# A change to a kernel

A Trainium2 kernel in raw Bass. Each change is traced through the code before it is run; then its result is given, and at the end why.

## The inputs

From the reference program:

~~~python
D_MODEL = 1024
BATCH = 1
SEQ = 1024
DEPTH = 2
GRID_W = 64
Q_BLOCK = 128
HEAD_DIM = 64
EPS = 1e-6
ROPE_THETA = 10000.0
A_HEADS = 8
A_KV_HEADS = 2
A_GROUPS = A_HEADS // A_KV_HEADS
A_Q = A_HEADS * HEAD_DIM
A_KV = A_KV_HEADS * HEAD_DIM
A_OUT = A_Q
B_HEADS = 8
B_NOPE = 64
B_ROPE = 32
B_V = 64
B_Q_LORA = 256
B_KV_LORA = 128
B_OUT = B_HEADS * B_V
C_HEADS = 16
C_KV_HEADS = 4
C_GROUPS = C_HEADS // C_KV_HEADS
C_Q = C_HEADS * HEAD_DIM
C_KV = C_KV_HEADS * HEAD_DIM
WINDOW = 128
EVEN_IN = A_Q + 2 * A_KV + A_OUT + B_Q_LORA + B_KV_LORA + B_ROPE + B_OUT
EVEN_MIX = A_OUT + B_OUT
ODD_IN = C_Q + 2 * C_KV + C_Q
ODD_MIX = C_Q
N_EVEN = (DEPTH + 1) // 2
N_ODD = DEPTH // 2
DEPTH_2 = 1
CHUNK = 64
D_MIX = D_MODEL
D_LRU = D_MIX // 2
LRU_BLOCKS = 8
LRU_BLOCK = D_LRU // LRU_BLOCKS
CONV_WIDTH = 4
LRU_C = 8.0
GLA_HEADS = 4
GLA_DV = (D_MIX - D_LRU) // GLA_HEADS
GLA_DK = GLA_DV // 2
GLA_K = GLA_HEADS * GLA_DK
GLA_V = GLA_HEADS * GLA_DV
GATE_RANK = 16
GATE_TAU = 16.0
def setup_inputs(seed=0):
    out = dict(first_inputs(seed))
    for name, value in second_inputs(seed + 1).items():
        if name != "x":
            out[name + "_2"] = value
    return out
def setup_inputs(seed=0):
    import zlib
    import numpy as np
    out = dict(_drawn_inputs(seed))
    spreads = {}
    factors = {'norm_w': 8.0,
     'a_q_norm': 8.0,
     'a_k_norm': 8.0,
     'b_q_lora_norm': 8.0,
     'b_kv_lora_norm': 8.0,
     'c_sink': 8.0,
     'norm1_2': 2.899,
     'lru_ba_2': 36.326,
     'lru_bi_2': 32.542,
     'gla_b_alpha_2': 8.0,
     'gla_norm_2': 6.818,
     'norm2_2': 4.29,
     'final_norm_2': 7.767,
     'conv_b_2': 3.217}
    for name, (base, spread) in spreads.items():
        noise = np.random.default_rng([zlib.crc32(name.encode()), seed]).standard_normal(out[name].shape)
        drawn = base * np.exp(spread * noise) if base else spread * noise
        out[name] = __import__('jax').numpy.asarray(drawn.astype(out[name].dtype))
    for name, factor in factors.items():
        out[name] = (out[name] * factor).astype(out[name].dtype)
    return out
~~~

## The kernel

This version passes the check below. Parts that the changes do not touch are left out, as marked.

~~~python
from contextlib import ExitStack
import numpy as np
import concourse.bass as bass
from concourse import mybir
F32 = mybir.dt.float32
F32R = mybir.dt.float32r
ALU = mybir.AluOpType
ACT = mybir.ActivationFunctionType
AX_X = mybir.AxisListType.X
P = 128
SEQ = 1024
DM = 1024
TT = SEQ // P
DT = DM // P
# ... lines 15 to 17 left out
GRID_W = 64
# ... lines 19 to 30 left out
E_Q, E_K, E_V, E_GA, E_CQ, E_CKV, E_KR, E_GB = 0, 512, 640, 768, 1280, 1536, 1664, 1696
O_Q, O_K, O_V, O_G = 0, 1024, 1280, 1536
S_LX, S_LG, S_Q, S_K, S_V, S_G, S_Z = 0, 512, 1024, 1280, 1536, 2048, 2560
def shape_constants():
# ... lines 35 to 43 left out
    row, col = tok // GRID_W, tok % GRID_W
# ... lines 45 to 47 left out
    at = angles(tok, B_ROPE)
# ... lines 49 to 56 left out
    at, where = 0, {}
# ... lines 58 to 61 left out
class Signal:
    def __init__(self, sem, known):
        self.sem, self.known, self.n, self.values = sem, known, 0, {}
    def up(self, *key, by=1):
        self.n += by
        self.values[key] = self.n
        return self.sem, by
    def landed(self, *key):
        return self.up(*key, by=16)
    def at(self, *key):
        return self.sem, (1 if self.known is None else self.known[key])
    def all_so_far(self):
        return self.sem, self.n
    def steps(self, *names):
        return [Step(self, name) for name in names]
# ... lines 77 to 79 left out
    def up(self, *key):
        return self.chain.up(self.name, *key)
    def at(self, *key):
        return self.chain.at(self.name, *key)
def rows(i, n=P):
    return slice(i * n, (i + 1) * n)
def halves(h):
    return slice(h * HALF, (h + 1) * HALF)
def build(nc, d, where, known):
    pe, act, dve, pool, sp = nc.tensor, nc.scalar, nc.vector, nc.gpsimd, nc.sync
    ctx = ExitStack()
    signals = {}
    def signal(name):
        signals[name] = Signal(ctx.enter_context(nc.semaphore(name)), known[name] if known else None)
        return signals[name]
    BASE = 16512
    def place(name, kb, shape, dt=F32):
        return nc.alloc_sbuf_tensor_at(name, shape, dt, offset=BASE + int(kb * 1024))
# ... lines 98 to 100 left out
    ps = ctx.enter_context(nc.psum_tensor("ps", [P, 8, HALF], F32))
    def pair(b, r=slice(0, P)):
        return ps[r, b:b + 2, :].rearrange("p b n -> p (b n)")
    MOD = place("MOD", 0, [P, 48])
    COLA = place("COLA", 0.25, [P, P])
    COLB = place("COLB", 0.75, [P, 48])
    GS = place("GS", 1.0, [P, 2, DT])
    ONEC = place("ONEC", 1.0625, [P, 1])
    CS = place("CS", 1.09375, [P, DT])
    MS, SR, RC, RC2 = (place(n, 1.125 + 0.03125 * i, [P, TT]) for i, n in enumerate(("MS", "SR", "RC", "RC2")))
    GAINS = place("GAINS", 1.25, [P, DT])
    QKG = place("QKG", 1.28125, [P, 5])
    S1 = place("S1", 1.3125, [P, TT])
    SML = place("SML", 1.34375, [P, 2, 3, TT])
    NM, RS, RI, MX, ES = (place(n, 1.53125 + 0.03125 * i, [P, 4]) for i, n in enumerate(("NM", "RS", "RI", "MX", "ES")))
# ... lines 116 to 118 left out
    IDENT = place("IDENT", 2.0625, [P, P])
# ... lines 120 to 123 left out
    X = place("X", 3, [P, DT, SEQ])
    SQX = place("SQX", 35, [P, 3, SEQ])
    MIX = place("MIX", 79.5, [P, DT, SEQ])
    T1 = place("T1", 111.5, [P, 2, SEQ])
# ... lines 128 to 130 left out
    HH = place("HH", 143.5, [P, DT, SEQ], F32R)
    HL = place("HL", 175.5, [P, DT, SEQ], F32R)
    class Stage:
        def __init__(self, x, squares, high, low):
            self.x, self.sq, self.high, self.low = x, squares, high, low
    FIRST = Stage(X, SQX, HH, HL)
    LAST = Stage(place("XF", 143.5, [P, DT, SEQ]), place("SQF", 67.25, [P, 3, SEQ]), None, None)
    class Tile:
        def __init__(self, pieces, kt=DT, m=P, gone="act", own=None, stacked=False):
            self.pieces, self.kt, self.m, self.gone, self.own, self.stacked = pieces, kt, m, gone, own, stacked
            self.out = 2 * m if stacked else m
    tiles = []
    def tile(*args, **more):
        tiles.append(Tile(*args, **more))
        return len(tiles) - 1
# ... lines 146 to 151 stand in the diff
            return WR[:, s, 0:w.kt, 0:w.m], WH[:, s, 0:w.kt, 0:w.m], WH[:, s, 0:w.kt, w.m:w.out]
        return w.own or tuple(x[:, s, 0:w.kt, 0:w.m] for x in (WR, WH, WL))
# ... lines 154 to 175 stand in the diff
    def pool_low(t):
        raw, high, low = places(t)
        pool.wait_ge(*w_high.at(t))
        pool.tensor_tensor(low[:, :, :], raw[:, :, :], high[:, :, :].bitcast(F32), ALU.subtract).then_inc(*w_low.up(t))
    def pe_feature(t, k, high, low):
        s, w = t % 2, tiles[t]
# ... lines 182 to 194 stand in the diff
        return last
    def pe_tile(t, high, low, made=None, beside=None):
        for k in range(tiles[t].kt):
            if made:
                pe.wait_ge(*made(k))
            pe_feature(t, k, high, low)
            if beside:
                beside(k)
    def pe_tile_freeing(t, high, low, freed):
        for k in range(tiles[t].kt):
            last = pe_feature(t, k, high, low)
            if k < tiles[t].kt - 1:
                last.then_inc(*freed.up(k))
    def pe_two_tiles(first, second, high, low, made):
        for k in range(DT - 2):
            pe.wait_ge(*made(k))
            pe_feature(first, k, high, low)
            pe_feature(second, k, high, low)
        for t in (first, second):
# ... lines 214 to 224 stand in the diff
    EVEN_QK = [tile(cols(even_in, E_Q + i * P)) for i in QK_ORDER]
    EVEN_GATES = [tile(cols(even_in, c0 + i * P)) for i in range(4) for c0 in (E_GA, E_GB)]
    EVEN_PROJ = EVEN_LAT + [EVEN_V, EVEN_KR] + EVEN_QK + EVEN_GATES
    uq = d["b_w_uq"][0].rearrange("(k p) (h e) -> p k h e", p=P, e=B_NOPE + B_ROPE)
    def nope(i):
        def pieces(dst):
            v = dst.rearrange("p k (h e) -> p k h e", h=2)
            return [(v[:, k, :, :], uq[:, k, 2 * i:2 * i + 2, 0:B_NOPE]) for k in range(2)]
        return pieces
    def ropes(i):
        def pieces(dst):
            v = dst.rearrange("p k (h e) -> p k h e", h=4)
            return [(v[:, k, :, :], uq[:, k, 4 * i:4 * i + 4, B_NOPE:]) for k in range(2)]
        return pieces
    B_PARTS = [("n", 0), ("k", 0), ("r", 0), ("r", 1), ("n", 1), ("k", 1), ("n", 2), ("k", 2), ("n", 3), ("k", 3)]
    uk = d["b_w_uk"][0].rearrange("c h e -> c (h e)")
    B_PROJ = [tile(cols(uk, i * P), kt=1) if part == "k" else tile((nope if part == "n" else ropes)(i), kt=2)
              for part, i in B_PARTS]
# ... lines 243 to 254 left out
    def act_two_tiles(first):
        act_high(first)
        act_high(first + 1)
    sq_made, sq_summed = signal("sq_made"), signal("sq_summed")
    tok_summed, ms_made, sr_made, rc_made = signal("tok_summed"), signal("ms_made"), signal("sr_made"), signal("rc_made")
    spread_made, spread_turned = signal("spread_made"), signal("spread_turned")
    def act_square(n, f, buffer=None, gain=1.0, made=sq_made, summed=sq_summed, at=FIRST):
# ... lines 262 to 264 left out
        act.activation(buffer[:, f % 2, :], at.x[:, f, :], ACT.Square, scale=gain).then_inc(*made.up(n, f))
# ... lines 266 to 281 left out
    def pe_stay_awake(n, bank):
        for _ in range(n):
            pe.matmul(ps[:, bank, 0:P], IDENT[:, :], IDENT[:, :], start=True, stop=True)
# ... lines 285 to 299 left out
    def dve_spread(n, rc, at=FIRST, spot=None):
        spot = at.sq[:, 0, :] if spot is None else spot
        dve.wait_ge(*rc_made.at(n))
        for h in range(2):
            dve.tensor_copy(spot[:, halves(h)].rearrange("p (t n) -> p t n", t=4),
                            rc[:, 4 * h:4 * h + 4].unsqueeze(2).to_broadcast([P, 4, P])).then_inc(*spread_made.up(n, h))
    def pe_spread(n, at=FIRST, spot=None, bank=6):
        spot = at.sq[:, 0, :] if spot is None else spot
        for t in range(TT):
            if t % 4 == 0:
                pe.wait_ge(*spread_made.at(n, t // 4))
            last = pe.transpose(pair(bank)[:, rows(t)], spot[:, rows(t)], IDENT[:, :])
        last.then_inc(*spread_turned.up(n))
    n_scaled, n_high, n_low = signal("n_scaled"), signal("n_high"), signal("n_low")
    def dve_normalize(n, gain, shift, turned=None, at=FIRST, plain=None):
        dve.wait_ge(*spread_turned.at(turned or n))
        for f in range(DT + 1):
# ... lines 317 to 323 left out
            if f:
                p = f - 1
                dve.wait_ge(*n_high.at(n, p))
                dve.scalar_tensor_tensor(at.low[:, p, :], T1[:, p % 2, :], shift[:, p:p + 1] if shift is not None else 0.0,
                                         at.high[:, p, :].bitcast(F32), ALU.add, ALU.subtract).then_inc(*n_low.up(n, p))
    def act_normalize(n, shift, beside={}, at=FIRST, plain=None):
        for f in range(DT):
            if f in beside:
                beside[f]()
            act.wait_ge(*n_scaled.at(n, f))
            act.activation(at.high[:, f, :], T1[:, f % 2, :], ACT.Identity,
                           bias=shift[:, f:f + 1] if shift is not None else 0.0).then_inc(*n_high.up(n, f))
# ... lines 336 to 338 left out
    def act_split_mix(n, mix):
        for f in range(DT):
            act.activation(HH[:, f, :], mix(f), ACT.Copy).then_inc(*m_high.up(n, f))
    def dve_split_mix(n, mix):
        for f in range(DT):
            dve.wait_ge(*m_high.at(n, f))
            dve.tensor_tensor(HL[:, f, :], mix(f), HH[:, f, :].bitcast(F32), ALU.subtract).then_inc(*m_low.up(n, f))
    def dve_last_residual(t, gate=None, at=FIRST):
        f = DT - 1
        dve.wait_ge(*w_used.at(t))
        for h in range(2):
            dve.scalar_tensor_tensor(at.x[:, f, halves(h)], ps[:, 2 * (t % 2) + h, :], gate[:, f:f + 1] if gate is not None else 1.0,
                                     at.x[:, f, halves(h)], ALU.mult, ALU.add).then_inc(*(ev_dve.up(t) if h else ev_dve.up(t, 0)))
    def dve_residual(t, f, gate=None, at=FIRST):
        dve.wait_ge(*w_used.at(t))
        dve.scalar_tensor_tensor(at.x[:, f, :], pair(2 * (t % 2)), gate[:, f:f + 1] if gate is not None else 1.0, at.x[:, f, :],
                                 ALU.mult, ALU.add).then_inc(*ev_dve.up(t))
    def act_out_tiles(ts, n, more=None, at=FIRST):
        for f, t in enumerate(ts):
            if f + 1 < DT:
                act_high(t + 1)
# ... lines 360 to 365 left out
        for h in range(2):
            act.wait_ge(*(ev_dve.at(t) if h else ev_dve.at(t, 0)))
            act_last_square(n, h, at=at)
# ... lines 369 to 378 stand in the diff
    rows_b = [("q_lora", d["b_q_lora_norm"], 2), ("kv_lora", d["b_kv_lora_norm"], 1),
              ("conv_w", d["conv_w_2"], 16), ("conv_b", d["conv_b_2"], 4), ("lru_ba", d["lru_ba_2"], 4),
              ("lru_bi", d["lru_bi_2"], 4), ("lambda", d["lru_lambda_2"], 4),
              ("b_alpha", d["gla_b_alpha_2"], 2), ("gla_norm", d["gla_norm_2"], 1)]
    col, packs = {}, []
    for pack, columns, of in ((PACKA, COLA, rows_a), (PACKB, COLB, rows_b)):
        r0 = 0
        for name, src, n in of:
            flat = src.rearrange(("a b c -> (a b c)", "a b -> (a b)", "a -> a")[3 - len(src.shape)])
            packs.append((pack[r0:r0 + n, :], flat.rearrange("(r p) -> r p", p=P)))
            col[name] = columns[:, r0:r0 + n]
            r0 += n
    for j, name in enumerate(("a_q_norm", "a_k_norm")):
        for h in range(2):
# ... lines 393 to 405 stand in the diff
    def sp_mod_rows(n):
        (layer, part), k = MOD_PARTS[n // DT], n % DT
        if n >= 2:
            sp.wait_ge(*mk_used.at(n - 2))
        sp.dma_start(MKW[:, n % 2, :], d["ada_w"][layer, rows(k), part * DM:(part + 1) * DM]).then_inc(*mk_loaded[n % 2].landed(n))
    def dve_mod_rows(n):
        k = n % DT
        w, c = MKW[:, n % 2, :], CS[:, k:k + 1]
# ... lines 414 to 421 left out
    def pe_mod_sums(m):
        pe.wait_ge(*mk_used.at(DT * m + DT - 1))
        if m:
            pe.wait_ge(*mod_made.at("part", m - 1))
        for i in range(DT):
            last = pe.matmul(ps[:, 6, i:i + 1], MKA[:, rows(i)], ONEC[:, 0:1], start=True, stop=True)
        last.then_inc(*mk_summed.up(m))
    def dve_mod_part(m):
        layer, part = MOD_PARTS[m]
        c = slice(24 * layer + 8 * part, 24 * layer + 8 * part + 8)
        dve.wait_ge(*mk_summed.at(m))
        dve.tensor_tensor(MOD[:, c], ps[:, 6, 0:DT], col["ada_b"][:, c], ALU.add).then_inc(*mod_made.up("part", m))
        if part == 1:
            dve.wait_ge(*mod_made.at("part", m))
            dve_mod_gain(layer)
    def dve_mod_gain(layer):
        dve.scalar_tensor_tensor(GS[:, layer, :], MOD[:, 24 * layer + 8:24 * layer + 16], 1.0,
# ... lines 439 to 565 stand in the diff
    VFA = place("VFA", 75, [P, SEQ])
    RG0, COSA, RSQ = place("RG0", 79.5, [P, 2, SEQ]), place("COSA", 87.5, [P, SEQ]), place("RSQ", 91.5, [P, 2, SEQ])
    SINA, RT2, RWD = place("SINA", 99.5, [P, SEQ]), place("RT2", 103.5, [P, SEQ]), place("RWD", 107.5, [P, SEQ])
    BLK = place("BLK", 43.5, [P, P])
    COSB, SINB = place("COSB", 111.5, [P, SEQ]), place("SINB", 115.5, [P, SEQ])
    LAT, SQ2, WDL = place("LAT", 3, [P, 3, SEQ]), place("SQ2", 15, [P, 3, SEQ]), place("WDL", 27, [P, 2, SEQ])
    CQH, CQL = place("CQH", 35, [P, 2, SEQ], F32R), place("CQL", 15, [P, 2, SEQ], F32R)
    CKH, CKL = place("CKH", 23, [P, 1, SEQ], F32R), place("CKL", 27, [P, 1, SEQ], F32R)
    KRR = place("KRR", 31, [P, SEQ])
    tables_in = signal("tables_in")
    rope_mm, rope_turned = signal("rope_pe").steps("mm", "turned")
    rope_swapped = [signal("rope_swapped0"), signal("rope_swapped1")]
    rope_copied, rope_sr = signal("rope_act").steps("copied", "sr")
    rope_ms, rope_rc, rope_spread, rope_parts, rope_added, rope_done = signal("rope_dve").steps(
        "ms", "rc", "spread", "parts", "added", "done")
    va_turned, va_copied, krs_high, krs_low = signal("va_turned"), signal("va_copied"), signal("krs_high"), signal("krs_low")
    lat_summed, lat_turned = signal("lat_pe").steps("summed", "turned")
    lat_copied, lat_sr, lat_high = signal("lat_act").steps("copied", "sr", "high")
    lat_ms, lat_rc, lat_spread, lat_scaled, lat_low = signal("lat_dve").steps("ms", "rc", "spread", "scaled", "low")
# ... lines 585 to 591 left out
    def sp_swap(r, src, dst, parts, width=16):
        for b in range(parts // width):
            sp.dma_start(dst[rows(b, width), :], src[rows(b ^ 1, width), :]).then_inc(*rope_swapped[r % 2].landed(r, b))
# ... lines 595 to 611 stand in the diff
                sp.wait_ge(*evicted(EVEN_KR))
                sp_swap(KR, RG0[:, (KR + 1) % 2, :], RT2, B_ROPE)
                sp.wait_ge(*lat_low.at(2))
            for n in MOD_ROWS.get(j, ()):
# ... lines 616 to 624 left out
    def act_rope_copy(t, r, gain, rows_=slice(0, P), square=True, G=None):
        g = (G if G is not None else RG0)[rows_, (r + 1) % 2, :]
        act.wait_ge(*w_used.at(t))
        if not square:
            act.activation(g, pair(2 * (t % 2), rows_), ACT.Copy, scale=gain).then_inc(*ev_act.up(t))
            return
        act.activation(g, pair(2 * (t % 2), rows_), ACT.Copy, scale=gain).then_inc(*rope_copied.up(r))
        act.activation(RSQ[rows_, r % 2, :], pair(2 * (t % 2), rows_), ACT.Square).then_inc(*ev_act.up(t))
# ... lines 633 to 652 left out
    def dve_rope_add(r, dst, cos, sin, rows_=slice(0, P)):
# ... lines 654 to 657 left out
        dve.tensor_tensor(dst, t2, g, ALU.add).then_inc(*rope_added.up(r))
# ... lines 659 to 663 left out
    def pe_latent_sums(c):
        pe.wait_ge(*ev_act.at(EVEN_LAT[c]))
        for n in range(TT):
            last = pe.matmul(ps[:, 4 + c, n:n + 1], SQ2[:, c, rows(n)], ONEC[:, 0:1], start=True, stop=True)
        last.then_inc(*lat_summed.up(c))
# ... lines 669 to 673 left out
    def pe_even_proj():
        def beside(j, k):
            r = j - 7
            if k == 3 and 0 <= r < 5:
# ... lines 678 to 681 left out
                pe.wait_ge(*ev_act.at(EVEN_QK[r]))
# ... lines 683 to 688 left out
            if (j, k) in LOOKS:
                i = LOOKS.index((j, k))
                if i == 0:
                    pe.wait_ge(*q_high.at("A", 1, 1))
# ... lines 693 to 704 stand in the diff
                pe_latent_turn(1)
            elif j == 5:
                pe.wait_ge(*lat_scaled.at(1))
                pe.wait_ge(*ev_act.at(EVEN_V))
                for n in range(TT):
                    last = pe.transpose(pair(4)[:, rows(n)], VFA[:, rows(n)], IDENT[:, :])
                last.then_inc(*va_turned.up())
            elif 7 <= j < 12:
                pe_rope_turn(j - 7)
# ... lines 714 to 721 stand in the diff
            act.activation(SML[:, n, 1, :], SML[:, n, 0, :], ACT.Sqrt).then_inc(*lat_sr.up(n))
    def act_latent_highs():
        for j, hi in enumerate((CQH[:, 0, :], CQH[:, 1, :], CKH[:, 0, :])):
# ... lines 725 to 737 stand in the diff
            elif j == 5:
                act_latent_highs()
            elif 7 <= j < 12:
# ... lines 741 to 750 left out
                act_a_query(1)
            elif j == 17:
                act.wait_ge(*mk_summed.at(3))
# ... lines 754 to 764 stand in the diff
                act.activation(RWD[0:B_ROPE, :], pair(2 * (t % 2), slice(B_ROPE, 2 * B_ROPE)), ACT.Copy).then_inc(
                    *kr_moved.up())
# ... lines 767 to 771 left out
            else:
                i = j - 10
                act.wait_ge(*(rope_added.at(3) if i < 2 else rope_done.at(4)))
                act_evict(t, MIX[:, i // 2 + 4 * (i % 2), :], ACT.Silu)
    def pool_even_proj():
        for t in EVEN_PROJ:
            pool_low(t)
        pool.wait_ge(*w_low.at(EVEN_PROJ[-1]))
# ... lines 780 to 785 left out
    def dve_latent_sums():
        dve.wait_ge(*lat_summed.at(1))
        dve.tensor_copy(S1[:, :], ps[:, 5, 0:TT]).then_inc(*lat_ms.up("second"))
        dve.wait_ge(*lat_ms.at("second"))
        dve.tensor_tensor(S1[:, :], ps[:, 4, 0:TT], S1[:, :], ALU.add).then_inc(*lat_ms.up("both"))
        dve.wait_ge(*lat_ms.at("both"))
        dve.tensor_scalar(SML[:, 0, 0, :], S1[:, :], 1.0 / B_QL, EPS, ALU.mult, ALU.add).then_inc(*lat_ms.up(0))
# ... lines 793 to 801 left out
        for j, (hi, lo, gain) in enumerate(((CQH[:, 0, :], CQL[:, 0, :], col["q_lora"][:, 0:1]),
                                            (CQH[:, 1, :], CQL[:, 1, :], col["q_lora"][:, 1:2]),
                                            (CKH[:, 0, :], CKL[:, 0, :], col["kv_lora"][:, 0:1]))):
# ... lines 805 to 894 left out
    QN, KN, QR = place("QN", 143.5, [P, 4, SEQ]), place("KN", 159.5, [P, 4, SEQ]), place("QR", 175.5, [P, 2, SEQ])
# ... lines 896 to 916 left out
    def act_query(D, h, piece):
# ... lines 918 to 924 left out
        else:
            src, at = QR[rows(h % 4, 32), h // 4, :], rope_parts_of(h)[piece - 3]
# ... lines 927 to 932 left out
    def rest_query(eng, D, h, piece):
# ... lines 934 to 943 left out
        else:
            src, parts = QR[rows(h % 4, 32), h // 4, :], rope_parts_of(h)
# ... lines 946 to 1042 left out
    def act_dense(D, beside=None):
        g = D.tag
        for s in range(N + 6):
# ... lines 1046 to 1054 left out
            if s < N:
# ... lines 1056 to 1058 left out
                act.activation(D.PR[:, s % 3, :], pair(2 * (s % 2)), ACT.Exp, bias=NM[:, c],
                               accum_out=RS[:, c]).then_inc(*e_done.up(g, s))
# ... lines 1061 to 1151 left out
    def pe_t_scores(D, u, k):
        g = D.tag
        passes = [D.passes(u, e) for e in range(2)]
        steps = [(n, e) for e in range(2) for n in range(len(passes[0]))]
        if k == 0:
            steps = sorted(steps)
# ... lines 1158 to 1249 left out
    def add_t_part(eng, D, u, k):
        g = D.tag
        eng.wait_ge(*t_exp.at(g, u, k, 1))
        if k == 1:
# ... lines 1254 to 1257 left out
            first = D.PT[:, 0, :, :]
        else:
# ... lines 1260 to 1262 left out
            first = D.SUM[u % 2][:, :, :]
# ... lines 1264 to 1425 left out
    def pe_b_proj():
        pe.wait_ge(*uv_low.at())
        for i, t in enumerate(B_PROJ):
# ... lines 1429 to 1435 left out
            high, low = (CKH, CKL) if B_PARTS[i][0] == "k" else (CQH, CQL)
# ... lines 1437 to 1440 left out
    def act_b_proj():
        for i, t in enumerate(B_PROJ):
            part, n = B_PARTS[i]
# ... lines 1444 to 1476 left out
    def dve_b_proj():
        for r in range(2):
            g, dst = BG[:, (r + 1) % 2, :], QR[:, r, :]
# ... lines 1480 to 1562 left out
    O_SUMS = {FIVE: ((0, 0), (0, 1), ALU.add), TWO: ((1, 0), (1, 1), ALU.add), ONE: ((0, 0), (1, 1), ALU.add),
              SEVEN: ((0, 1), (1, 1), ALU.subtract), SIX: ((1, 0), (0, 0), ALU.subtract)}
    O_PLAIN = {THREE: (0, 0), FOUR: (1, 1)}
# ... lines 1566 to 1576 left out
    O_WS = [place(f"O_WS{i}", kb + 2, [P, DT // 2, P]) for i, kb in enumerate(O_SLOT)]
    GST = place("GST", 51, [P, 2, SEQ])
    O_RSUM = {THREE: O_S3R[:, :, :], SIX: O_RAW[:, K1, T_2], FOUR: O_RAW[:, K2, T_1], ONE: O_RAW[:, K2, T_2], SEVEN: O_RAW[:, K1, T_1]}
    O_X = {THREE: (O_S3[:, 0], O_S3[:, 1]), FIVE: (HH[:, K2, T_2], HL[:, K2, T_2]), TWO: (HH[:, K1, T_1], HL[:, K1, T_1]),
# ... lines 1581 to 1647 left out
    def pe_odd_product(q):
# ... lines 1649 to 1657 left out
        high, low = O_X[o]
# ... lines 1659 to 1687 left out
    def act_odd_weight(q):
        j, o = O_STEPS[q]
        if o in O_SUMS:
            act.wait_ge(*od_wsum.at(q))
            src = O_WS[q % ORING][:, :, :]
        else:
# ... lines 1694 to 1699 left out
            src = od_block(j, *O_PLAIN[o])
# ... lines 1701 to 1764 left out
    def pool_odd_low(q):
        j, o = O_STEPS[q]
        pool.wait_ge(*od_whigh.at(q))
        src = O_WS[q % ORING][:, :, :] if o in O_SUMS else od_block(j, *O_PLAIN[o])
# ... lines 1769 to 1839 left out
            dve.tensor_scalar(SP8[:, 6, :], SP8[:, 6, :], 1.0 / (2 * k + 1), None, ALU.add).then_inc(*soft.up("sum", k))
# ... lines 1841 to 1877 left out
    C_RS, C_RI, C_NM = (place(n, 117.5 + 0.03125 * i, [P, 2, 4]) for i, n in enumerate(("C_RS", "C_RI", "C_NM")))
# ... lines 1879 to 1947 left out
        last = len(O_STEPS)
# ... lines 1949 to 2020 left out
    def act_c_raise(g, p, e):
# ... lines 2022 to 2027 left out
        act.activation(C_PR[g % 2][:, hd, c0:WIN + 1], C_SB[:, hd, c0:WIN + 1], ACT.Exp, bias=C_NM[:, g % 2, hd:hd + 1],
                       scale=-1.0, accum_out=C_RS[:, g % 2, hd:hd + 1]).then_inc(*c_raised.up(g, p, e))
# ... lines 2030 to 2115 left out
    def act_odd_out():
        act.wait_ge(*c_mixed.at(NG - 1))
        act_split_mix(1, mix_of)
        def gained(f, h=None):
            gain = col["final_norm"][:, f:f + 1]
# ... lines 2121 to 2176 left out
        dve_spread(2, RC, spot=SQX[:, 1, :])
        dve.wait_ge(*gains_made.at())
    VT, SS, VG = place("VT", 3, [P, TT, GLA_V]), place("SS", 19, [P, 2, NCH, P]), place("VG", 19, [P, 4, SEQ])
    ZT, INS, LA0 = place("ZT", 35, [P, SEQ]), place("INS", 39, [P, SEQ]), place("LA0", 43, [P, SEQ])
    BD, LX, QG = place("BD", 47, [P, 4, 2, P]), place("LX", 51, [P, 2, SEQ + 3]), place("QG", 51, [P, 2, SEQ])
    CV, RG, INV, AG, E2 = (place(n, 59.25 + 4 * i, [P, SEQ]) for i, n in enumerate(("CV", "RG", "INV", "AG", "E2")))
    IG = place("IG", 103.5, [P, SEQ])
    GATE = place("GATE", 71.25, [P, 2, SEQ])
# ... lines 2185 to 2294 left out
    def pe_second_proj():
# ... lines 2296 to 2315 left out
        first, second = S_PROJ[0], S_PROJ[1]
# ... lines 2317 to 2431 left out
    def dve_evict_scaled(j):
        t = S_PROJ[j]
        dst, scale = (GATE[:, j % 2, :], 1.0) if j >= 13 else (QG[:, j - 11, :], Q_SCALE) if j >= 11 else (VG[:, j - 7, :], 1.0) \
# ... lines 2435 to 2598 left out
        act_out_tiles(S_OUT, 3, more, at=LAST)
# ... lines 2600 to 2615 left out
        dve_last_residual(t, at=LAST)
# ... lines 2617 to 2689 left out
    def act_weight_high(j, o):
        q = at_use(j, o)
        if is_sum(j, o):
            act.wait_ge(*ws_sum.at(q))
            src = WSR[:, q % RING, :, :]
        else:
# ... lines 2696 to 2698 left out
            src = w_block(*plain_block(j, o))
        act.activation(WSH[:, q % RING, :, :], src, ACT.Copy).then_inc(*ws_high.up(q))
    def pool_weight_low(j, o):
        q = at_use(j, o)
        src = WSR[:, q % RING, :, :] if is_sum(j, o) else w_block(*plain_block(j, o))
# ... lines 2704 to 2778 left out
    def pe_ffn_out(j, n, first=True, last=True):
# ... lines 2780 to 2838 left out
        for i, dst in enumerate({M3: (CG[:, N2], CU[:, N2]), M5: (CG[:, N1],), M2: (CU[:, N1],)}[o]):
# ... lines 2840 to 2932 left out
    def dve_add(j, name, after, dst, a, b, op=ALU.add, copied=None, waits=()):
# ... lines 2934 to 3163 left out
~~~

## The check

Each version is built for the chip and then run in the instruction-level simulator with its race detector on. The run must end, and the outputs must be finite and agree with the reference within bounds. A version can fail by a data race, a semaphore race, a deadlock, NaN or inf, wrong values, a read of memory that it has not written, or a refusal by the build. The simulator fills memory that was never written with NaN and refuses most reads of bytes that still belong to an earlier tile.

## Change 1, to the kernel above

~~~diff
--- before.py
+++ after.py
@@ -146,6 +146,8 @@
     def cols(w, c0, m=P):
         v = w.rearrange("(k p) n -> p k n", p=P)
         return lambda dst: [(dst, v[:, :, c0:c0 + m])]
+    def bank_of(t):
+        return 4 if t == 2 else 2 * (t % 2)
     def places(t):
         s, w = t % 2, tiles[t]
         if w.stacked:
@@ -154,22 +156,25 @@
     def own_places(name, *kbs):
         return tuple(place(f"{name}{i}", kb, [P, DT, P], F32 if i == 0 else F32R)[:, :, :] for i, kb in enumerate(kbs))
     w_loaded = [signal("w_loaded0"), signal("w_loaded1")]
+    third_in = signal("third_in")
     w_high, w_low, w_used = signal("w_high"), signal("w_low"), signal("w_used")
     ev_act, ev_dve = signal("ev_act"), signal("ev_dve")
     def evicted(t):
         return (ev_act if tiles[t].gone == "act" else ev_dve).at(t)
+    def w_in(t):
+        return third_in if t == 2 else w_loaded[t % 2]
     def sp_weights(t):
-        if t >= 2:
+        if t > 2:
             sp.wait_ge(*w_low.at(t - 2))
         raw, _, _ = places(t)
         for dst, src in tiles[t].pieces(raw):
-            sp.dma_start(dst, src).then_inc(*w_loaded[t % 2].landed(t))
+            sp.dma_start(dst, src).then_inc(*w_in(t).landed(t))
     def act_high(t):
         raw, high, _ = places(t)
         user = t - 2
         while user >= 0 and tiles[user].own:
             user -= 2
-        act.wait_ge(*w_loaded[t % 2].at(t))
+        act.wait_ge(*w_in(t).at(t))
         if user >= 0:
             act.wait_ge(*w_used.at(user))
         act.activation(high[:, :, :], raw[:, :, :], ACT.Copy).then_inc(*w_high.up(t))
@@ -182,13 +187,13 @@
         _, wh, wl = places(t)
         if k == 0:
             pe.wait_ge(*w_low.at(t))
-            if t >= 2:
+            if t > 2:
                 pe.wait_ge(*evicted(t - 2))
         both = WH[:, s, 0:w.kt, 0:w.out]
         terms = ((both, high), (both, low)) if w.stacked else ((wh, high), (wh, low), (wl, high))
         for n, (wt, x) in enumerate(terms):
             for h in range(2):
-                last = pe.matmul(ps[0:w.out, 2 * s + h, :], wt[:, k, :], x[:, k, halves(h)],
+                last = pe.matmul(ps[0:w.out, bank_of(t) + h, :], wt[:, k, :], x[:, k, halves(h)],
                                  start=(k == 0 and n == 0), stop=(k == w.kt - 1 and n == len(terms) - 1))
         if k == w.kt - 1:
             last.then_inc(*w_used.up(t))
@@ -214,11 +219,23 @@
             for k in range(DT - 2, DT):
                 pe.wait_ge(*made(k))
                 pe_feature(t, k, high, low)
+    def pe_three_tiles(high, low, made, before):
+        ts = range(3)
+        for k in range(DT - 1):
+            before(k)
+            pe.wait_ge(*made(k))
+            for t in ts:
+                pe_feature(t, k, high, low)
+        before(DT - 1)
+        pe.wait_ge(*made(DT - 1))
+        for t in (1, 0, 2):
+            pe_feature(t, DT - 1, high, low)
     def act_evict(t, dst, func=ACT.Copy, scale=1.0):
         act.wait_ge(*w_used.at(t))
         act.activation(dst, pair(2 * (t % 2), slice(0, tiles[t].out)), func, scale=scale).then_inc(*ev_act.up(t))
     even_in, odd_in, second_in = d["even_w_in"][0], d["odd_w_in"][0], d["w_in_2"][0]
-    EVEN_LAT = [tile(cols(even_in, E_CQ + i * P)) for i in range(3)]
+    LAT_THIRD = own_places("LAT_THIRD", 35, 39, 43)
+    EVEN_LAT = [tile(cols(even_in, E_CQ + i * P), own=LAT_THIRD if i == 2 else None) for i in range(3)]
     EVEN_V = tile(cols(even_in, E_V))
     EVEN_KR = tile(cols(even_in, E_KR, B_ROPE), m=B_ROPE, gone="dve", stacked=True)
     QK_ORDER = (4, 0, 1, 2, 3)
@@ -369,10 +386,10 @@
             if more:
                 more(DT - 1, h)
     XIN = place("XIN", 47, [P, TT, DM])
-    AWK, ACK = place("AWK", 79.5, [P, 4, 2 * DM]), place("ACK", 145.5, [P, 2 * DM])
-    XN = place("XN", 175.5, [P, DT, SEQ])
+    AWC, ACK = place("AWC", 79.5, [P, 4, DT, 2 * P]), place("ACK", 47, [P, 2, 2 * P])
+    SQJ, RC_SPOT, RCS = place("SQJ", 143.5, [P, 2, SEQ]), place("RC_SPOT", 151.5, [P, SEQ]), place("RCS", 203.5, [P, SEQ])
     MKW, MKA = place("MKW", 3, [P, 2, DM]), place("MKA", 11, [P, DM])
-    PACKA, PACKB = place("PACKA", 143.5, [P, P]), place("PACKB", 144, [P, P])
+    PACKA, PACKB = place("PACKA", 155.5, [P, P]), place("PACKB", 2.9375 + 48.0625, [P, P])
     rows_a = [("c", d["c"], 8), ("norm_w", d["norm_w"], 16), ("ada_b", d["ada_b"], 48),
               ("final_norm", d["final_norm"], 8), ("norm1", d["norm1_2"], 8), ("norm2", d["norm2_2"], 8),
               ("final2", d["final_norm_2"], 8)]
@@ -393,13 +410,13 @@
             packs.append((PACKB[r0 + j:r0 + j + 1, h * HD:(h + 1) * HD], d[name]))
         col[name] = COLB[:, r0 + j:r0 + j + 1]
     ident_in, packs_in = signal("ident_in"), signal("packs_in")
-    x_in = [signal("x_in0"), signal("x_in1")]
     awk_loaded = [signal(f"awk_loaded{i}") for i in range(4)]
-    act_scaled = signal("act_scaled")
-    awk_used, ack_summed, sums_made, xn_made = signal("awk_used"), signal("ack_summed"), signal("sums_made"), signal("xn_made")
+    awk_used, ack_summed, sums_made = signal("awk_used"), signal("ack_summed"), signal("sums_made")
     packs_clear, packs_turned, cols_copied, cs_made = (signal("packs_clear"), signal("packs_turned"), signal("cols_copied"),
                                                        signal("cs_made"))
-    x_turned, x_copied, x_spilled, x_back = signal("x_turned"), signal("x_copied"), signal("x_spilled"), signal("x_back")
+    x_turned, x_spilled, x_back = signal("x_turned"), signal("x_spilled"), signal("x_back")
+    x_copied_act, rcs_made = signal("x_copied_act").steps("x", "rcs")
+    x_copied_dve = signal("x_copied_dve")
     mk_loaded = [signal("mk_loaded0"), signal("mk_loaded1")]
     mk_used, mk_summed, mod_made = signal("mk_used"), signal("mk_summed"), signal("mod_made")
     MOD_PARTS = [(0, 2), (1, 0), (1, 1), (1, 2)]
@@ -439,127 +456,171 @@
                                  col["norm_w"][:, 8 * layer:8 * layer + 8], ALU.add, ALU.mult).then_inc(
             *mod_made.up(layer, "gain"))
         dve.wait_ge(*mod_made.at(layer, "gain"))
+    BY_PE, BY_ACT = 4, (3, 5)
+    def x_copied(f):
+        return (x_copied_act if f in BY_ACT else x_copied_dve).at(f)
+    def sp_pack(pack):
+        for i, (dst, src) in enumerate(packs):
+            if (i < len(rows_a)) == (pack == 0):
+                sp.dma_start(dst, src).then_inc(*packs_in.landed(i))
+    def sp_mod_columns(f):
+        if f < 4:
+            sp.wait_ge(*awk_loaded[f].at("x", f))
+        else:
+            sp.wait_ge(*ack_summed.at(f - 4))
+        for part in range(2):
+            src = d["ada_w"][0, :, part * DM + f * P:part * DM + (f + 1) * P].rearrange("(k p) n -> p k n", p=P)
+            sp.dma_start(AWC[:, f % 4, :, rows(part)], src).then_inc(*awk_loaded[f % 4].landed(f, part))
     def sp_start():
         sp.dma_start(IDENT[:, :], const("ident")).then_inc(*ident_in.landed())
-        for i in range(2):
-            sp.dma_start(XIN[:, 4 * i:4 * i + 4, :], d["x"][0].rearrange("(t p) n -> p t n", p=P)[:, 4 * i:4 * i + 4, :]).then_inc(
-                *x_in[i].landed())
-        sp.wait_ge(*packs_clear.at())
-        for i, (dst, src) in enumerate(packs):
-            sp.dma_start(dst, src).then_inc(*packs_in.landed(i))
-        for k in range(DT):
-            if k >= 4:
-                sp.wait_ge(*awk_used.at(k - 4))
-            sp.dma_start(AWK[:, k % 4, :], d["ada_w"][0, rows(k), 0:2 * DM]).then_inc(*awk_loaded[k % 4].landed(k))
+        for i in range(4):
+            sp.dma_start(XIN[:, 2 * i:2 * i + 2, :], d["x"][0].rearrange("(t p) n -> p t n", p=P)[:, 2 * i:2 * i + 2, :]).then_inc(
+                *awk_loaded[i].landed("x", i))
+        sp.wait_ge(*packs_clear.at("a"))
+        sp_pack(0)
+        for t in range(3):
+            sp_weights(t)
+            sp_mod_columns(t)
+        sp_mod_columns(3)
+        sp.wait_ge(*packs_clear.at("b"))
+        sp_pack(1)
+        for f in range(4, DT):
+            sp_mod_columns(f)
+    def pe_start_turn(f):
+        if f >= 3:
+            pe.wait_ge(*x_copied(f - 3))
+        for t in range(TT):
+            if f == 0 and t % 2 == 0:
+                pe.wait_ge(*awk_loaded[t // 2].at("x", t // 2))
+            last = pe.transpose(pair(2 * (f % 3))[:, rows(t)], XIN[:, t, rows(f)], IDENT[:, :])
+        last.then_inc(*x_turned.up(f))
+    def pe_mod_columns(f):
+        if f >= 2:
+            pe.wait_ge(*mod_made.at(0, "sum", f - 2))
+        if f >= BY_PE:
+            pe.wait_ge(*awk_used.at(f, DT - 1))
+            for part in range(2):
+                last = pe.matmul(ps[:, 6 + f % 2, 2 * f + part:2 * f + part + 1], ACK[:, f % 2, rows(part)], ONEC[:, 0:1], start=True,
+                                 stop=True)
+        else:
+            if f == 0:
+                pe.wait_ge(*cs_made.at())
+                pe.wait_ge(*rcs_made.at())
+            pe.wait_ge(*awk_loaded[f % 4].at(f, 1))
+            for part in range(2):
+                for k in range(DT):
+                    last = pe.matmul(ps[:, 6 + f % 2, 2 * f + part:2 * f + part + 1], AWC[:, f % 4, k, rows(part)], CS[:, k:k + 1],
+                                     start=(k == 0), stop=(k == DT - 1))
+        last.then_inc(*ack_summed.up(f))
     def pe_start():
         pe.wait_ge(*ident_in.at())
+        pe_start_turn(0)
+        pe_start_turn(1)
+        pe.wait_ge(*packs_in.at(len(rows_a) - 1))
+        pe.transpose(ps[:, 6, 0:P], PACKA[:, :], IDENT[:, :]).then_inc(*packs_turned.up("a"))
+        for f in range(2, 5):
+            pe_start_turn(f)
+        pe.wait_ge(*cols_copied.at("a"))
+        pe_spread(0, spot=RC_SPOT)
+        for f in range(5, DT):
+            pe_start_turn(f)
+        for f in range(DT):
+            pe.wait_ge(*x_copied(f))
+        pe_mod_columns(0)
+        pe_stay_awake(10, 0)
+        pe_mod_columns(1)
+        pe_stay_awake(10, 0)
+    def pe_packs():
+        pe.wait_ge(*mod_made.at(0, "sum", DT - 1))
         pe.wait_ge(*packs_in.at(len(packs) - 1))
-        pe.transpose(ps[:, 4, 0:P], PACKA[:, :], IDENT[:, :])
-        pe.transpose(ps[:, 4, P:2 * P], PACKB[:, :], IDENT[:, :]).then_inc(*packs_turned.up())
-        for i in range(2):
-            pe.wait_ge(*x_in[i].at())
-        for f in range(DT):
-            if f >= 2:
-                pe.wait_ge(*x_copied.at(f - 2))
-            for t in range(TT):
-                last = pe.transpose(pair(2 * (f % 2))[:, rows(t)], XIN[:, t, rows(f)], IDENT[:, :])
-            last.then_inc(*x_turned.up(f))
-            if f == 3:
-                pe_spread(0)
-        pe.wait_ge(*cols_copied.at())
-        pe.wait_ge(*x_copied.at(DT - 1))
-        pe_stay_awake(10, 0)
-        for half in range(2):
-            pe.wait_ge(*awk_used.at(DT - 1, half))
-            for m in range(8 * half, 8 * half + 8):
-                last = pe.matmul(ps[:, 4, m:m + 1], ACK[:, rows(m)], ONEC[:, 0:1], start=True, stop=True)
-            last.then_inc(*ack_summed.up(half))
-        pe_stay_awake(20, 0)
+        pe.transpose(ps[:, 7, 0:P], PACKB[:, :], IDENT[:, :]).then_inc(*packs_turned.up("b"))
+    def act_start_copy(f):
+        act.wait_ge(*x_turned.at(f))
+        act.activation(X[:, f, :], pair(2 * (f % 3)), ACT.Copy).then_inc(*x_copied_act.up(f))
     def act_start():
         for t in range(TT):
-            act.wait_ge(*x_in[t // 4].at())
+            act.wait_ge(*awk_loaded[t // 2].at("x", t // 2))
             if t >= 2:
                 act.wait_ge(*sums_made.at(t - 2))
-            act.activation(SQX[:, t % 2, :], XIN[:, t, :], ACT.Square, accum_out=S1[:, t:t + 1]).then_inc(*sums_made.up(t))
-            if t == 2:
-                act.wait_ge(*cols_copied.at())
-                act.activation(CS[:, :], col["c"], ACT.Silu).then_inc(*cs_made.up())
+            act.activation(SQJ[:, t % 2, :], XIN[:, t, :], ACT.Square, accum_out=S1[:, t:t + 1]).then_inc(*sums_made.up(t))
         act_root(0)
-        for f in range(DT):
-            act.wait_ge(*x_turned.at(f))
-            act.activation(X[:, f, :], pair(2 * (f % 2)), ACT.Copy).then_inc(*x_copied.up(f))
-    def dve_row_block(k):
-        dve.wait_ge(*awk_loaded[k % 4].at(k))
-        if k:
-            dve.wait_ge(*awk_used.at(k - 1))
-        w, c = AWK[:, k % 4, :], CS[:, k:k + 1]
-        if k == 0:
-            dve.tensor_scalar(ACK[:, :], w, c, None, ALU.mult).then_inc(*awk_used.up(k))
-        elif k < DT - 1:
-            dve.scalar_tensor_tensor(ACK[:, :], w, c, ACK[:, :], ALU.mult, ALU.add).then_inc(*awk_used.up(k))
-        else:
-            for half in range(2):
-                n = slice(half * DM, (half + 1) * DM)
-                dve.scalar_tensor_tensor(ACK[:, n], w[:, n], c, ACK[:, n], ALU.mult, ALU.add).then_inc(*awk_used.up(k, half))
-    def dve_scaled(f):
-        dve.wait_ge(*x_copied.at(f))
-        dve.tensor_tensor(XN[:, f, :], X[:, f, :], pair(6), ALU.mult).then_inc(*xn_made.up(f))
+        act.wait_ge(*cols_copied.at("a"))
+        act.activation(CS[:, :], col["c"], ACT.Silu).then_inc(*cs_made.up())
+        act_start_copy(3)
+        act.wait_ge(*spread_turned.at(0))
+        act.activation(RCS[:, :], pair(6), ACT.Copy).then_inc(*rcs_made.up())
+        act_high(0)
+        act_start_copy(5)
+    def dve_start_copy(f):
+        dve.wait_ge(*x_turned.at(f))
+        dve.tensor_copy(X[:, f, :], pair(2 * (f % 3))).then_inc(*x_copied_dve.up(f))
+    def dve_mod_sum(f):
+        dve.wait_ge(*awk_loaded[f % 4].at(f, 1))
+        if f == BY_PE:
+            dve.wait_ge(*x_turned.at(DT - 1))
+        elif f >= BY_PE + 2:
+            dve.wait_ge(*ack_summed.at(f - 2))
+        for k in range(DT):
+            w, c = AWC[:, f % 4, k, :], CS[:, k:k + 1]
+            if k:
+                dve.wait_ge(*awk_used.at(f, k - 1))
+                dve.scalar_tensor_tensor(ACK[:, f % 2, :], w, c, ACK[:, f % 2, :], ALU.mult, ALU.add).then_inc(*awk_used.up(f, k))
+            else:
+                dve.wait_ge(*cs_made.at())
+                dve.tensor_scalar(ACK[:, f % 2, :], w, c, None, ALU.mult).then_inc(*awk_used.up(f, k))
     def dve_start():
         dve.memset(ONEC[:, :], 1.0)
-        dve.memset(PACKA[:, :], 0.0)
-        dve.memset(PACKB[:, :], 0.0).then_inc(*packs_clear.up())
-        dve.wait_ge(*packs_turned.at())
-        dve.tensor_copy(COLA[:, :], ps[:, 4, 0:P])
-        dve.tensor_copy(COLB[:, :], ps[:, 4, P:P + 48]).then_inc(*cols_copied.up())
-        dve.wait_ge(*cs_made.at())
-        dve_row_block(0)
-        dve_row_block(1)
+        dve.memset(PACKA[:, :], 0.0).then_inc(*packs_clear.up("a"))
+        dve_start_copy(0)
+        dve_start_copy(1)
         dve.wait_ge(*sums_made.at(TT - 1))
         dve.tensor_scalar(MS[:, :], S1[:, :], 1.0 / DM, EPS, ALU.mult, ALU.add).then_inc(*ms_made.up(0))
-        dve_row_block(2)
+        dve.wait_ge(*packs_turned.at("a"))
+        dve.tensor_copy(COLA[:, :], ps[:, 6, 0:P]).then_inc(*cols_copied.up("a"))
+        dve_start_copy(2)
         dve.wait_ge(*sr_made.at(0))
         dve.reciprocal(RC[:, :], SR[:, :]).then_inc(*rc_made.up(0))
-        dve_spread(0, RC)
-        for k in range(3, 6):
-            dve_row_block(k)
-        dve.wait_ge(*spread_turned.at(0))
+        dve_spread(0, RC, spot=RC_SPOT)
+        for f in (4, 6, 7):
+            dve_start_copy(f)
+        dve.memset(PACKB[:, :], 0.0).then_inc(*packs_clear.up("b"))
+    def dve_scaled(f):
+        m = slice(f, f + DT + 1, DT)
+        dve.wait_ge(*ack_summed.at(f))
+        dve.tensor_tensor(MOD[:, m], ps[:, 6 + f % 2, 2 * f:2 * f + 2], col["ada_b"][:, m], ALU.add).then_inc(*mod_made.up(0, "sum", f))
+        dve.wait_ge(*mod_made.at(0, "sum", f))
+        dve.scalar_tensor_tensor(GS[:, 0, f:f + 1], MOD[:, DT + f:DT + f + 1], 1.0, col["norm_w"][:, f:f + 1], ALU.add,
+                                 ALU.mult).then_inc(*mod_made.up(0, "gain", f))
+        dve.wait_ge(*mod_made.at(0, "gain", f))
+        dve.wait_ge(*x_copied(f))
+        if f == 0:
+            dve.wait_ge(*rcs_made.at())
+        if f >= 2:
+            dve.wait_ge(*n_low.at(0, f - 2))
+        dve.scalar_tensor_tensor(T1[:, f % 2, :], X[:, f, :], GS[:, 0, f:f + 1], RCS[:, :], ALU.mult, ALU.mult).then_inc(
+            *n_scaled.up(0, f))
+    def dve_lower(f):
+        dve.wait_ge(*n_high.at(0, f))
+        dve.scalar_tensor_tensor(HL[:, f, :], T1[:, f % 2, :], MOD[:, f:f + 1], HH[:, f, :].bitcast(F32), ALU.add,
+                                 ALU.subtract).then_inc(*n_low.up(0, f))
+    def dve_modulate():
         dve_scaled(0)
-        dve_row_block(6)
         dve_scaled(1)
-        dve_row_block(7)
-        dve_scaled(2)
-        dve.wait_ge(*ack_summed.at(1))
-        dve.tensor_tensor(MOD[:, 0:16], ps[:, 4, 0:16], col["ada_b"][:, 0:16], ALU.add).then_inc(*mod_made.up(0, "sum", "first"))
-        dve.wait_ge(*mod_made.at(0, "sum", "first"))
-        dve_mod_gain(0)
-    def dve_modulate():
-        for f in range(DT + 1):
-            if f < DT and f % 2:
-                if f >= 2:
-                    dve.wait_ge(*n_low.at(0, f - 2))
-                dve.wait_ge(*xn_made.at(f))
-                dve.tensor_scalar(T1[:, f % 2, :], XN[:, f, :], GS[:, 0, f:f + 1], MOD[:, f:f + 1], ALU.mult,
-                                  ALU.add).then_inc(*n_scaled.up(0, f))
-            if f:
-                p = f - 1
-                dve.wait_ge(*n_high.at(0, p))
-                dve.tensor_tensor(HL[:, p, :], T1[:, p % 2, :], HH[:, p, :].bitcast(F32), ALU.subtract).then_inc(
-                    *n_low.up(0, p))
-            if f + 3 < DT:
-                dve_scaled(f + 3)
+        dve_lower(0)
+        for f in range(2, DT):
+            dve_scaled(f)
+            dve_lower(f - 1)
+            if f + 2 in range(BY_PE, DT):
+                dve_mod_sum(f + 2)
+        dve_lower(DT - 1)
+        dve.wait_ge(*packs_turned.at("b"))
+        dve.tensor_copy(COLB[:, :], ps[:, 7, 0:48]).then_inc(*cols_copied.up("b"))
     def act_modulate():
-        act.wait_ge(*mod_made.at(0, "gain"))
         for f in range(DT):
-            if f % 2 == 0:
-                if f >= 2:
-                    act.wait_ge(*n_low.at(0, f - 2))
-                act.wait_ge(*xn_made.at(f))
-                act.activation(T1[:, 0, :], XN[:, f, :], ACT.Identity, bias=MOD[:, f:f + 1],
-                               scale=GS[:, 0, f:f + 1]).then_inc(*act_scaled.up(f))
-                act.wait_ge(*act_scaled.at(f))
-            else:
-                act.wait_ge(*n_scaled.at(0, f))
-            act.activation(HH[:, f, :], T1[:, f % 2, :], ACT.Copy).then_inc(*n_high.up(0, f))
+            act.wait_ge(*n_scaled.at(0, f))
+            act.activation(HH[:, f, :], T1[:, f % 2, :], ACT.Identity, bias=MOD[:, f:f + 1]).then_inc(*n_high.up(0, f))
+            if f < 2:
+                act_high(f + 1)
     QKA = place("QKA", 47, [P, 5, SEQ])
     VA = place("VA", 67, [P, TT, P])
     KRS = place("KRS", 71, [P, SEQ], F32R)
@@ -595,17 +656,15 @@
     def swap_landed(r, parts, width=16):
         return rope_swapped[r % 2].at(r, parts // width - 1)
     def sp_even_proj():
-        sp_weights(EVEN_PROJ[0])
-        sp_weights(EVEN_PROJ[1])
-        sp_weights(EVEN_PROJ[2])
-        sp.wait_ge(*x_copied.at(DT - 1))
+        for f in range(DT):
+            sp.wait_ge(*x_copied(f))
         sp.dma_start(d["spill"], X[:, :, :]).then_inc(*x_spilled.landed(0))
         for j, t in enumerate(EVEN_PROJ):
             if 0 < j < len(EVEN_PROJ) - 2:
                 sp_weights(t + 2)
             if j == 0:
-                sp.wait_ge(*ack_summed.at(1))
                 sp.wait_ge(*n_low.at(0, DT - 1))
+                sp.wait_ge(*w_used.at(2))
                 for i, (dst, n) in enumerate(((COSA, "cosA"), (SINA, "sinA"), (BLK, "blk64"), (COSB, "cosB"), (SINB, "sinB"))):
                     sp.dma_start(dst[:, :], const(n)).then_inc(*tables_in.landed(i))
             if j == 5:
@@ -693,12 +752,20 @@
                     pe.wait_ge(*t_rest.at("A", 0, "key"))
                     pe.wait_ge(*rope_done.at(4))
                 pe_t_look(A, 0, i)
-        pe_two_tiles(EVEN_PROJ[0], EVEN_PROJ[1], HH, HL, lambda k: n_low.at(0, k))
+        def before(k):
+            for f in {0: (2,), DT - 1: ()}.get(k, (k + 2,)):
+                if f < DT:
+                    pe_mod_columns(f)
+            if k == DT - 1:
+                pe_packs()
+        pe_three_tiles(HH, HL, lambda k: n_low.at(0, k), before)
         for j, t in enumerate(EVEN_PROJ):
-            if j > 1:
+            if j > 2:
                 pe_tile(t, HH, HL, beside=lambda k: beside(j, k))
-            if 1 <= j < 4:
-                pe_latent_sums(j - 1)
+            if j == 3:
+                pe.wait_ge(*ev_act.at(EVEN_LAT[2]))
+                for c in range(3):
+                    pe_latent_sums(c)
             elif j == 4:
                 pe.wait_ge(*tables_in.at(4))
                 pe_latent_turn(0)
@@ -714,8 +781,8 @@
     def act_latent(c):
         t = EVEN_LAT[c]
         act.wait_ge(*w_used.at(t))
-        act.activation(LAT[:, c, :], pair(2 * (t % 2)), ACT.Copy).then_inc(*lat_copied.up(c))
-        act.activation(SQ2[:, c, :], pair(2 * (t % 2)), ACT.Square).then_inc(*ev_act.up(t))
+        act.activation(LAT[:, c, :], pair(bank_of(t)), ACT.Copy).then_inc(*lat_copied.up(c))
+        act.activation(SQ2[:, c, :], pair(bank_of(t)), ACT.Square).then_inc(*ev_act.up(t))
     def act_latent_roots():
         for n in range(2):
             act.wait_ge(*lat_ms.at(n))
@@ -725,13 +792,16 @@
             act.wait_ge(*lat_scaled.at(j))
             act.activation(hi, LAT[:, j, :], ACT.Copy).then_inc(*lat_high.up(j))
     def act_even_proj():
-        act_two_tiles(EVEN_PROJ[0])
         act_modulate()
         act.wait_ge(*qk_gains.at())
+        act_high(3)
+        act.wait_ge(*x_spilled.at(0))
+        for c in (1, 0, 2):
+            act_latent(c)
         for j, t in enumerate(EVEN_PROJ):
-            if j == 0:
-                act_high(t + 2)
-            elif 1 < j < len(EVEN_PROJ) - 1:
+            if j < 3:
+                continue
+            if j < len(EVEN_PROJ) - 1:
                 act_high(t + 1)
             if j == 4:
                 act_latent_roots()
@@ -754,11 +824,7 @@
                 act_a_edge(0)
                 act.wait_ge(*w_low.at(EVEN_PROJ[16]))
                 act_t_wide(A, 0)
-            if j < 3:
-                if j == 0:
-                    act.wait_ge(*x_spilled.at(0))
-                act_latent(j)
-            elif j == 3:
+            if j == 3:
                 act_evict(t, VFA[:, :])
             elif j == 4:
                 act.wait_ge(*w_used.at(t))
~~~

### Trace

1. The hunks in order.
   - `bank_of`: tile 2 moves to PSUM banks 4 and 5.
   - Weights: new semaphore `third_in` and `w_in`; `sp_weights` and `pe_feature` drop their slot waits for t = 2; `act_high` changes only its load wait.
   - `pe_feature` writes through `bank_of(t)`.
   - `pe_three_tiles` is added, its last feature in the order (1, 0, 2); tile 2 gets its own places `LAT_THIRD` at 35, 39 and 43 KB.
   - Places: `AWC`, `ACK`, `SQJ`, `RC_SPOT`, `RCS`, `PACKA`, `PACKB`; `XN` and `AWK` go.
   - Semaphores: `x_in`, `act_scaled` and `xn_made` go; `x_copied` splits by engine.
   - Start and modulation are rewritten: banks 0-5 for X turns, 6 and 7 for packs, spread and column sums.
   - `sp_even_proj`, `pe_even_proj` and `act_even_proj` are reordered, and `act_latent` reads through `bank_of(t)`; tables also wait on `w_used.at(2)`.

2. Is `awk_loaded` a semaphore race, with x pieces and columns sharing it? Slot f < 4 gets 16 from x, and `sp.wait_ge(*awk_loaded[f].at("x", f))` precedes the column DMAs that raise it to 48. Only the full 48 is waited on for them. Slot reuse at f + 4 waits `ack_summed.at(f - 4)`, and PE reaches that only after `awk_loaded[f % 4].at(f, 1)` for that load. Each stage is fully landed before the next starts.

3. Could `packs_in.at(len(rows_a) - 1)` = 7·16 be met by pack B DMAs? Pack B follows `packs_clear.at("b")`, which DVE raises after `dve_start_copy(7)`. That needs `x_turned` 7, which PE issues after the pack A wait. Closed.

4. New places over old bytes. `PACKB` (51 to 51.5) and `ACK` (47 to 49) lie in `XIN` (47 to 79). DVE reaches both after `x_turned` 7 for the PE reads, and `sums_made.at(TT - 1)` covers the ACT reads. `RC_SPOT` and `PACKA` lie in `HH` features 2 and 3; ACT has waited `spread_turned.at(0)` and `cols_copied.at("a")` before writing there. `RCS` (203.5 to 207.5) is exactly `HL[:, 7, :]`; `dve_lower(7)` waits `n_high.at(0, 7)`, which follows `n_scaled` 7, the last read of `RCS`. Its end is 16512 + 212480 = 228992 bytes, below 229376.

5. PSUM. Bank 6 takes the pack A transpose, then the spread after `cols_copied.at("a")`, then column sums after `rcs_made`. Column f uses bank 6 + f % 2, and f >= 2 waits `mod_made.at(0, "sum", f - 2)`, so PE and DVE stay on separate banks. Tile 2's banks 4 and 5 are free once PE has waited every `x_copied(f)`. `pe_stay_awake` writes bank 0 after the same waits.

6. Values. `MOD[:, f:f+9:8]` names columns f and f + 8, matching parts 0 and 1 in PSUM columns 2f and 2f + 1. For f < 4 the eight matmuls over k use `start=(k == 0)`; for f >= 4 DVE accumulates over k, with `awk_used.at(f, k - 1)` between steps, and the product with `ONEC` sums partitions. Both give the same projection.

7. Does the ring between PE and DVE close on itself? `before(0)` asks for columns 2 and needs sum 0; `before(2)` asks for columns 4 and needs `awk_used.at(4, 7)`. DVE runs `dve_mod_sum(4)` after `dve_scaled(2)` and `dve_lower(1)`, whose inputs are columns 2 and `n_high` 1. In the last trip `pe_packs` needs sum 7, which needs columns 7 from `before(5)`. That ring is open provided ACT keeps delivering `n_high`.

8. Does ACT keep delivering? Its queue: `act_high(0)` in `act_start`, then in `act_modulate`: HH 0, `act_high(1)`, HH 1, `act_high(2)`, HH 2 and on.
   - `act_high(0)`: user = -2, no use wait.
   - `act_high(1)`: user = -1, no use wait.
   - `act_high(2)`: `user = t - 2` gives 0. `while user >= 0 and tiles[user].own` tests tile 0, not tile 2. `EVEN_LAT` gives `own=LAT_THIRD` only for i == 2, so `tiles[0].own` is None and the loop stops at user = 0. Then `if user >= 0: act.wait_ge(*w_used.at(user))` makes ACT wait for `w_used.at(0)`.

9. Who raises `w_used` for tile 0? Only `pe_feature` at `k == w.kt - 1`, that is k = 7, within the final `for t in (1, 0, 2)` loop; its count there is 2, after tile 1. Before that PE must pass `pe_feature(2, 0, ...)`, where `pe.wait_ge(*w_low.at(t))` asks for `w_low` of tile 2. `pool_low(2)` waits `w_high.at(2)`, which is raised by the very activation that ACT holds behind `w_used.at(0)`. So ACT waits for PE, PE for Pool, and Pool for ACT.

10. Could an earlier increment fill `w_used`? The start phase uses `ack_summed`, `x_turned`, `packs_turned` and `spread_turned`, never `w_used`. It stands at 0 when PE stalls after tiles 0 and 1 have run feature 0. A second cycle exists as well: tile 0's last feature needs `n_low.at(0, 7)`, hence HH 7 from ACT, queued behind the same wait. ScalarE's queue is strict FIFO, as the Trainium skill's PSUM page states, so HH 2 cannot pass the blocked instruction.

11. The diff removed the analogous waits for tile 2 in `sp_weights` and `pe_feature` (`t > 2`) but left this one. Previously PE ran tiles 0 and 1 to the end through `pe_two_tiles`, and `act_high(t + 2)` came after `act_modulate`, so the wait could be met.

12. Remaining places. Tile 4 waits `evicted(2)`; the eviction order (1, 0, 2) makes that cover tile 0's banks. The table `BLK` at 43.5, over `LAT_THIRD` low, waits for `w_used.at(2)`. Neither adds a fault.

13. The one fault is the three-engine cycle at `act_high(2)`. It occurs on every schedule, before any output is written, and no race found precedes it. The forecast is a deadlock.

Verdict before the run: it deadlocks (chance of passing: 3 in 100).

### Result

The version deadlocked.

~~~text
DeadlockException: Deadlock detected!
simulate(): machine quiescent with 38 timeline(s) still parked — deadlock:
  core 0 I-1044: parked on SemWait { wait: SyncWait { sync_type: semaphore, id: 104, ant_name: Some("w_low"), wait_mode: sem_ge_imm, wait_value: Some(3), wait_reg: None }, receive_overhead_ns: 29 }
  core 0 I-13726: parked on SemWait { wait: SyncWait { sync_type: semaphore, id: 105, ant_name: Some("w_used"), wait_mode: sem_ge_imm, wait_value: Some(2), wait_reg: None }, receive_overhead_ns: 8 }
[cut]
~~~

## Trying a fix

Steps 8 and 9 found it: `w_low` 3 (I-1044) matches PE's wait for tile 2, and `w_used` 2 (I-13726) ACT's `w_used.at(0)`; the message is cut. Tile 2 writes `LAT_THIRD`, not slot 0, so `act_high` must skip this wait, as `sp_weights` and `pe_feature` do.

~~~diff
--- before.py
+++ after.py
@@ -176,5 +176,5 @@
             user -= 2
         act.wait_ge(*w_in(t).at(t))
-        if user >= 0:
+        if t > 2 and user >= 0:
             act.wait_ge(*w_used.at(user))
         act.activation(high[:, :, :], raw[:, :, :], ACT.Copy).then_inc(*w_high.up(t))
~~~

ACT reaches HH 2 after loading tile 2, Pool raises `w_low` to 3, and PE continues. Tile 2's high part goes to its own 39 KB place, which PE first reads after `w_low`. Tile 4 still waits for tile 0, since the loop skips tile 2. No count or space changes. The remaining risk is a second fault in the reordered latent or later left-out code, which this run never reached. Chance of passing: 83 in 100.

The patched version failed with a data race.

~~~text
RaceCondition: Single-core race (core 0)
READ(COLB_51) without proper synchronization with prior op WRITE(COLB_51) which is DVE instruction #79, but this READ is only synchronized with DVE instructions through #77.
Prior Instruction I-17475 : DVE TensorCopy wait:S[packs_turned]>=2 out=[dt.float32@COLB_51_set:[[48, 128], [1, 48]]] in=[dt.float32@ps_set+3584:[[4096, 128], [1, 48]]]  update:S[cols_copied]++1
Current Instruction I-17476 : DVE TensorScalarPtr out=[dt.float32@QKG_60_set:[[5, 128], [1, 4]]] in=[dt.float32@COLB_51_set+38:[[48, 128], [0, 4]], 0.125] op0=AluOpType.mult reverse0=False op1=AluOpType.bypass reverse1=False apply_transpose=False is_tensor_scalar_addr=False is_scalar_tensor_tensor=False is_tensor_tensor_scan=False negate_second_output=False 
~~~

### A second try, on top of the first

The run shows the deadlock gone; a fault that it hid now appears. The prior instruction, I-17475, is DVE's last line in `dve_modulate`: `tensor_copy` of `ps[:, 7, 0:48]`, element 3584, into `COLB`, DVE instruction #79. I-17476 is a left-out `DVE` instruction reading `COLB` column 38 into `QKG`, synchronized only through #77. Column 38 fits `a_q_norm`: the nine `rows_b` entries total 38. Only `packs_turned` precedes the copy, and queue order does not make its write visible. The change set this off by moving the copy from `dve_start`, where later waits followed it, to the end of `dve_modulate`. DVE must wait for `cols_copied` "b" there, which also covers its later `COLB` readers. The `COLA` copy already has waits on ACT and PE, which waited for it, before DVE reads it.

~~~diff
--- before.py
+++ after.py
@@ -616,4 +616,5 @@
         dve.wait_ge(*packs_turned.at("b"))
         dve.tensor_copy(COLB[:, :], ps[:, 7, 0:48]).then_inc(*cols_copied.up("b"))
+        dve.wait_ge(*cols_copied.at("b"))
     def act_modulate():
         for f in range(DT):
~~~

The wait counts the copy's own increment, the second on `cols_copied`, so DVE passes it once the copy completes and cannot close a cycle. `QKG` and the latent gains then read `COLB` after its write. No count or place changes. The remaining risk is another fault later in the latent, rope or eviction order, parts of which are left out and which the failed runs never reached. Chance of passing: 80 in 100.

The patched version passed the check.

The run confirms, in the simulator and not on a chip, that the kernel passes with both hunks. The `t > 2` condition drops a wait that tile 2 never needed; the `cols_copied` wait gives DVE the order that its reads of `COLB` lacked. Neither adds surplus order or takes back part of the change. DVE gives up starting those reads before the copy completes. The second hunk was not tested without the first, and no other printed place needs the same mending.

## Why change 1 failed

A wait can be met only if the increments that it counts have come already or can still come while the wait blocks; the code's order of queues decides this.

The second fault has its own rule: off TensorE, a compute instruction that reads what an earlier compute instruction on the same engine wrote needs a wait that implies the write's completion, or an explicit drain, between the two. The Trainium skill's Vector engine page says that the pipeline drain does not make such a read safe. Before the change, `dve_start` waited for `cs_made`, which ACT raised after waiting for `cols_copied`.

A chip would hang on the first fault too: the semaphore cycle is in the program, and the Trainium skill's hang guide lists unsatisfiable waits as a cause of hangs.

The trace in hindsight. The trace reached the cause of the deadlock; steps 8 and 9 decided it, and the run bears them out. Recounting 48 for the column loads, 7·16 = 112, and 228992 against 229376 confirms those numbers.

Step 2 misstates an index: the column load f + 4 waits `ack_summed.at(f)`, since the `f - 4` in `sp_mod_columns` counts from the load's own f. Its conclusion stands.

Step 13's "one fault" is false. The race on `COLB` was there as well, hidden behind the deadlock, and the trace never tested DVE's reads of `COLB` against its own copy at the end of `dve_modulate`. The line that reads it into `QKG` is left out, but `a_q_norm` and `q_lora` are printed as columns of `COLB`, so the moved copy could have been questioned. Its remark that no race found precedes the deadlock holds, since this one comes after it. The patched version has both faults removed.

To carry over. When a tile gets its own buffers and joins an interleaved loop with earlier tiles, check every wait derived from its index, in each engine's helper, against the point where the new loop raises that semaphore. When a copy moves, check also which later wait made it visible to its own engine's readers.
